# A change to a kernel

A Trainium2 kernel in Tile. Each change is traced through the code before it is run; then its result is given, and at the end why.

## The inputs

From the reference program:

~~~python
D_MODEL = 1024
BATCH = 1
SEQ = 128
DEPTH = 1
DEC_BATCH = 1
DEC_SEQ = 1024
PAST_LEN = 128
GRID_W = 64
POS_BASE = 10000.0
D_SSD = 1024
SSD_HEAD_DIM = 64
SSD_HEADS = D_SSD // SSD_HEAD_DIM
SSD_GROUPS = 2
SSD_HPG = SSD_HEADS // SSD_GROUPS
SSD_STATE = 128
SSD_CONV = 3
SSD_CHUNK = 128
SSD_CONV_DIM = D_SSD + 2 * SSD_GROUPS * SSD_STATE
D_SGU = 1024
SGU_GROUPS = 8
SGU_GROUP_DIM = D_SGU // SGU_GROUPS
SGU_CHUNK = 128
D_FF = 4 * D_MODEL
D_IN_PROJ = D_SSD + SSD_CONV_DIM + 2 * SSD_HEADS + 2 * D_SGU + 2 * D_MODEL
DN_ALPHA = (2.0 * DEPTH) ** 0.25
DN_BETA = (8.0 * DEPTH) ** -0.25
EPS = 1e-5
kernel_name = 'hybrid_ssd_sgu_diffusion_step'
~~~

The reference program's inputs, by name, type and shape:

~~~text
x_prompt: float32 [1, 128, 1024]
x_sample: float32 [1, 1024, 1024]
state_ssd_fwd: float32 [1, 1, 16, 64, 128]
state_ssd_bwd: float32 [1, 1, 16, 64, 128]
c: float32 [1, 1024]
c_ctx: float32 [1024]
w_ada: float32 [1, 1024, 6144]
b_ada: float32 [1, 6144]
w_in: float32 [1, 1024, 6688]
conv_w: float32 [1, 3, 1536]
conv_b: float32 [1, 1536]
dt_bias_fwd: float32 [1, 16]
dt_bias_bwd: float32 [1, 16]
a_log_fwd: float32 [1, 16]
a_log_bwd: float32 [1, 16]
d_skip: float32 [1, 16]
ssd_norm_w: float32 [1, 1024]
sgu_ln_g: float32 [1, 1024]
sgu_ln_b: float32 [1, 1024]
w_spatial: float32 [1, 8, 128, 128]
b_spatial: float32 [1, 8, 128]
w_proj_a: float32 [1, 1024, 1024]
w_proj_b: float32 [1, 1024, 1024]
w_out: float32 [1, 1024, 1024]
ln1_g: float32 [1, 1024]
ln1_b: float32 [1, 1024]
w_ff1: float32 [1, 1024, 4096]
w_ff2: float32 [1, 4096, 1024]
ln2_g: float32 [1, 1024]
ln2_b: float32 [1, 1024]
~~~

## The kernel

This version passes the check below. Parts that the changes do not touch are left out, as marked.

~~~python
from collections import deque
from contextlib import ExitStack
import numpy as np
import concourse.bass as bass
import concourse.tile as tile
from concourse import mybir
from concourse._compat import with_exitstack
F32 = mybir.dt.float32
F32R = mybir.dt.float32r
I32 = mybir.dt.int32
AF = mybir.ActivationFunctionType
ALU = mybir.AluOpType
AX = mybir.AxisListType
ADD, SUB, MUL, MIN, MAX = ALU.add, ALU.subtract, ALU.mult, ALU.min, ALU.max
P = 128
D = 1024
KT = 8
TB = 384
NB = 3
NC = 9
NL = 8
W = NC * P
H = 16
FF = 4096
GRID = 64
ALPHA = 2.0 ** 0.25
EPS = 1e-5
FT = FF // P
@with_exitstack
def tile_trunk(ctx: ExitStack, tc: tile.TileContext, I, O):
    nc = tc.nc
    V, A, G, T = nc.vector, nc.scalar, nc.gpsimd, nc.tensor
    dma = nc.sync.dma_start
    def pool(stack, name, bufs=1, space=None):
        kw = {"reuse_waits": "tile"} if space is None else {"space": space}
        if space == bass.MemoryType.PSUM:
            kw["reuse_waits"] = "tile"
        return stack.enter_context(tc.tile_pool(name=name, bufs=bufs, **kw))
    dram = pool(ctx, "dram", 1, bass.MemoryType.DRAM)
    FB = dram.tile([NC, 2, H, P], F32, name="FB")
    HB = dram.tile([NL, P, D], F32, name="HB")
    GLOG = dram.tile([16, P, W], F32, name="GLOG")
    YZ = dram.tile([KT, P, W], F32, name="YZ")
    XT = dram.tile([KT, P, W], F32, name="XT")
    MB = dram.tile([KT, P, W], F32, name="MB")
    GROW = dram.tile([2, 2, D], F32, name="GROW")
    XP = dram.tile([NL, P, D], F32, name="XP")
    NX = dram.tile([NC, P, D], F32, name="NX")
    HID = dram.tile([FT, P, W], F32, name="HID")
    const = pool(ctx, "const")
    wp = pool(ctx, "wp", 2)
    blk = pool(ctx, "blk")
    NBLK, NBLK2 = 9, 3
    def block(pl, dtype, name, bufs):
        return pl.tile([P, KT, TB], dtype, name=name, tag="blk", bufs=bufs)
    pcol = const.tile([P, 138], F32, name="pcol")
    ident = const.tile([P, P], F32, name="ident")
    modc = [const.tile([P, KT, 2, 2], F32, name=f"mod{i}") for i in range(3)]
# ... lines 59 to 66 left out
    alog = pcol[:, 129:130]
    def split(raw, hi, lo, eng):
        A.activation(hi, raw, AF.Copy)
        if eng is None:
            for e, cs in ((G, slice(0, 512)), (V, slice(512, D))):
                e.tensor_tensor(lo[:, cs], raw[:, cs], hi[:, cs], op=SUB)
        else:
            eng.tensor_tensor(lo, raw, hi, op=SUB)
    def mm3(ps, s, m, first, last):
        T.matmul(ps, s[0], m[0], start=first, stop=False)
        T.matmul(ps, s[0], m[1], start=False, stop=False)
        return T.matmul(ps, s[1], m[0], start=False, stop=last)
    wsrc = []
    for n, src in (("xbc", [I["w_xbc"][i] for i in range(12)]),
                   ("gb", [I["w_gb"][i] for i in range(KT)]), ("ga", [I["w_ga"][i] for i in range(KT)]),
                   ("z", [I["w_z"][i] for i in range(KT)]),
                   ("v", [I["w_v"][i % 8] for i in range(24)]),
                   ("u", [I["w_u"][i] for i in range(KT)]),
                   ("pb", [I["w_proj_b"][i] for i in range(KT)]), ("pa", [I["w_proj_a"][i] for i in range(KT)]),
                   ("out", [I["w_out"][i % 8] for i in range(24)])):
        wsrc += [(n, s) for s in src]
    wsrc += [("ff1", I["w_ff1"][i]) for i in range(FT)]
    state = {"raw": 0, "split": 0, "use": 0}
    raws, pairs = deque(), deque()
    lo_eng = {"eng": lambda i: G}
    behind, FINE = {}, {0: 4, 1: 2}
    ORDERED = mybir.DependencyInfo(mybir.DependencyClass.NoSync, mybir.DependencyReason.DATA)
    def order(ins, first):
        tc.add_manual_dep(ins.ins, first.ins.name, ORDERED, reason="queue order")
    def cuts_of(i):
        n = FINE.get(i, 1)
        return [slice(j * D // n, (j + 1) * D // n) for j in range(n)]
    def more_raw(n):
        while state["raw"] < min(n, len(wsrc)):
            i = state["raw"]
            raw = wp.tile([P, D], F32, name="w_raw", tag="w_raw")
            raws.append(raw)
            for cs in cuts_of(i):
                ins = dma(out=raw[:, cs], in_=wsrc[i][1][:, cs])
            state["last"] = ins
            if i in behind:
                order(ins, behind[i])
            state["raw"] += 1
    def more_split(n):
        while state["split"] < min(n, len(wsrc)):
            i = state["split"]
            raw = raws.popleft()
            if i == 2:
                t = blk.tile([P, 3, D], F32R, name="w_blk", tag="blk", bufs=NBLK)
                hi, lo = t[:, 0, :], t[:, 1, :]
            else:
                hi = wp.tile([P, D], F32R, name="w_hi", tag="w_hi")
                lo = wp.tile([P, D], F32R, name="w_lo", tag="w_lo")
            for cs in cuts_of(i):
                split(raw[:, cs], hi[:, cs], lo[:, cs], lo_eng["eng"](i))
            pairs.append((hi, lo))
            state["split"] += 1
    def take(kind, ahead=1, more=1):
        i = state["use"]
        assert wsrc[i][0] == kind, (wsrc[i][0], kind)
        more_raw(i + ahead + 1)
        more_split(i + 1)
        more_split(i + ahead + 1)
        more_raw(i + ahead + 1 + more)
        state["use"] += 1
        hi, lo = pairs.popleft()
        return hi, lo
    def take_fm(kind, ahead=1, more=1):
        hi, lo = take(kind, ahead, more)
        return hi.rearrange("p (k f) -> p k f", f=P), lo.rearrange("p (k f) -> p k f", f=P)
    def fm_block(pm, w, act, b, evict):
        ps = pm.tile([P, TB], F32, name="mm_ps", tag="mm")
        for k in range(KT):
            done = mm3(ps, (w[0][:, k, :], w[1][:, k, :]), (act[b][0][:, k, :], act[b][1][:, k, :]),
                       k == 0, k == KT - 1)
        state["mm"] = done
        evict(b, ps)
        return done
    def fm_tile(pm, w, act, evict, blocks=range(NB)):
        for b in blocks:
            fm_block(pm, w, act, b, evict)
    def tm_half(pm, kind, act_b, evict, early=None):
        pss = [pm.tile([P, 512], F32, name="mm_ps", tag="mm") for _ in range(3)]
        for kp in range(4):
            hi, lo = take(kind)
            if early and kp == 0:
                early()
            for tt in range(3):
                for kk in range(2):
                    k = 2 * kp + kk
                    ts = slice(tt * P, (tt + 1) * P)
                    ws = slice(kk * 512, (kk + 1) * 512)
                    mm3(pss[tt], (act_b[0][:, k, ts], act_b[1][:, k, ts]), (hi[:, ws], lo[:, ws]),
                        k == 0, k == KT - 1)
        for tt in range(3):
            evict(tt, pss[tt])
    def ln_stats(srcs, pl, st=None, root=False):
        if st is None:
            st = pl.tile([P, 2, 6], F32, name="ln_st", tag="ln_st", bufs=2)
        for i, s in enumerate(srcs):
            V.bn_stats(st[:, i, :], s)
        mv = pl.tile([P, 3], F32, name="ln_mv", tag="ln_mv", bufs=3)
        V.bn_aggr(mv[:, 0:2], st)
        x = mv[:, 1:2]
        V.tensor_scalar(x, x, EPS, None, op0=ADD)
        y = pl.tile([P, 1], F32, name="ln_y", tag="ln_y", bufs=3)
        t = pl.tile([P, 1], F32, name="ln_t", tag="ln_t", bufs=3)
# ... lines 174 to 176 left out
        else:
            V.tensor_scalar(y.bitcast(I32), x.bitcast(I32), 1, None, op0=ALU.logical_shift_right)
            V.tensor_scalar(y.bitcast(I32), y.bitcast(I32), -1, 0x5F3759DF, op0=MUL, op1=ADD)
        for it in range(2 if root else 0, 3):
# ... lines 181 to 184 left out
        return mv
    stA = ExitStack()
    psA = ExitStack()
    pmA = pool(psA, "pmA", 3, bass.MemoryType.PSUM)
    pxA = pool(psA, "pxA", 1, bass.MemoryType.PSUM)
    def aux(shape, name, tag, bufs):
        return pxA.tile(shape, F32, name=name, tag=tag, bufs=bufs)
    bcs = pool(stA, "bcs")
    qp = pool(stA, "qp")
    stC = ExitStack()
    cz = pool(stC, "cz")
    st0 = ExitStack()
    up = pool(st0, "up")
    PARTS = ((1, 0), (4, 3), (2, 5))
    def ada_setup(pl):
        bad = pl.tile([P, KT, 6], F32, name="bad")
        V.tensor_copy(bad, bada)
        for i in (1, 4):
            V.tensor_scalar(bad[:, :, i:i + 1], bad[:, :, i:i + 1], 1.0, None, op0=ADD)
        return bad
    def ada_dots(pair, k, wt, crow, junk, outs):
        for i in range(2):
            for v in range(2):
                V.scalar_tensor_tensor(wt[:, i, :] if v else junk, wt[:, i, :], 1.0, crow[:, v, :], op0=MUL, op1=MUL,
                                       accum_out=outs[:, k, i, v:v + 1])
    def ada_bias(pair, bad):
        for i in range(2):
            c = PARTS[pair][i]
            m = modc[pair][:, :, i, :]
            V.tensor_tensor(m, m, bad[:, :, c:c + 1].broadcast_to([P, KT, 2]), op=ADD)
    ccol = up.tile([P, KT, 32], F32, name="ccol")
    dma(out=ccol, in_=I["ccol"])
    dma(out=pcol, in_=I["pcol"])
    A.activation(ccol, ccol, AF.Silu)
    bad = ada_setup(cz)
    posr = up.tile([P, 4, 16], F32, name="posr")
    posc = up.tile([P, 4, GRID], F32, name="posc")
    spare, halves = [], {}
    def fetch_ada(hf):
        halves[hf] = []
        for kc in range(KT):
            if not spare:
                t = blk.tile([P, 3, D], F32, name="ada_b", tag="blk", bufs=NBLK)
                spare.extend(t[:, j, :] for j in range(3))
            wt = spare.pop(0)
            dma(out=wt, in_=I["w_ada0"][hf, kc])
            halves[hf].append(wt)
    def ada_half(hf, pt):
        for kc in range(KT):
            for q in range(4):
                T.matmul(pt[32 * q:32 * q + 32, 0:256], ccol[:, kc, :], halves[hf][kc][:, q * 256:(q + 1) * 256],
                         start=kc == 0, stop=kc == KT - 1)
        asb = up.tile([P, 256], F32, name="asb", tag="asb", bufs=2)
        A.activation(asb, pt[:, 0:256], AF.Copy)
        tp = pt[:, 256:512].rearrange("p (f c) -> p f c", f=2)
        for f in range(2):
            T.transpose(tp[:, f, :], asb[:, f * P:(f + 1) * P], ident)
        for q in range(4):
            i, k0 = q // 2, 4 * hf + 2 * (q % 2)
            c = PARTS[0][i]
            V.tensor_tensor(modc[0][:, k0:k0 + 2, i, :], tp[:, :, 32 * q:32 * q + 2],
                            bad[:, k0:k0 + 2, c:c + 1].broadcast_to([P, 2, 2]), op=ADD)
    fetched = []
    def fetch(k):
        if k < KT:
            xt = up.tile([P, W], F32, name="xt", tag="xt", bufs=5)
            xdma = dma(out=xt, in_=I["xT"][k])
            for i in BEHIND.get(k, ()):
                behind[i] = xdma
            fetched.append(xt)
    lo_eng["eng"] = lambda i: V
    BEHIND = {3: (2,), KT - 1: (3,)}
    fetch_ada(0)
    dma(out=ident, in_=I["ident"])
    dma(out=posr, in_=I["posr"])
    dma(out=posc, in_=I["posc"])
    fetch(0)
    wdt = up.tile([P, KT, 32], F32, name="wdt")
    dma(out=wdt, in_=I["w_dt"])
    first = [take_fm("xbc", 0, 0), take_fm("xbc", 0, 0)]
    fetch(1)
    fetch_ada(1)
    for k in range(2, 5):
        fetch(k)
    ada_half(0, pmA.tile([P, 512], F32, name="ada_ps", tag="mm"))
    hT = [(block(blk, F32R, f"hTh{b}", NBLK), block(blk, F32R, f"hTl{b}", NBLK)) for b in range(NB)]
    accs = [[pmA.tile([P, TB], F32, name="mm_ps", tag="mm") for _ in range(3)],
            [aux([P, TB], "mm2_ps", "y", 2) for _ in range(2)] + [aux([P, TB], "mm2_ps", "tp", 2)]]
    dtp = aux([P, TB], "dt_ps", "st", 1)
    def product(i, b, k):
        mm3(accs[i][b], (first[i][0][:, k, :], first[i][1][:, k, :]), (hT[b][0][:, k, :], hT[b][1][:, k, :]),
            k == 0, k == KT - 1)
    def mod_cols(k, v):
        return [modc[0][:, k, i, v:v + 1] for i in range(2)]
    def block_products(k, b):
        ht = fetched[k]
        split(ht[:, b * TB:(b + 1) * TB], hT[b][0][:, k, :], hT[b][1][:, k, :], V)
        T.matmul(dtp[32 * b:32 * b + 32, :], wdt[:, k, :], ht[:, b * TB:(b + 1) * TB], start=k == 0, stop=k == KT - 1)
        for i in range(2):
            product(i, b, k)
    for k in range(KT):
        ht = fetched[k]
        if k == 5:
            first.append(take_fm("xbc", 0, 0))
        if k == 2:
            ada_half(1, aux([P, 512], "ada_ps", "tp", 2))
        sc, sh = mod_cols(k, 1)
        A.activation(ht[:, 1024:W], ht[:, 1024:W], AF.Identity, bias=sh, scale=sc)
        sc, sh = mod_cols(k, 0)
        hl = ht[:, 0:1024].rearrange("p (r w) -> p r w", w=GRID)
        if k < 4:
            V.tensor_scalar(posr[:, k, :], posr[:, k, :], sc, sh, op0=MUL, op1=ADD)
# ... lines 297 to 300 left out
        V.scalar_tensor_tensor(hl, hl, sc, pos, op0=MUL, op1=ADD)
        for b in range(NB):
            block_products(k, b)
        fetch(k + 5)
    st0.close()
    st1 = ExitStack()
    cvp = pool(st1, "cvp")
    lo_eng["eng"] = lambda i: G
    QT = qp.tile([P, NC, 4, H], F32, name="QT")
    eal = qp.tile([P, 2, NC, H], F32, name="eal")
    wfb = qp.tile([P, 2, NC, H], F32, name="wfb")
    anc = cvp.tile([P, 1], F32, name="anc")
    A.activation(anc, alog, AF.Exp)
    V.tensor_scalar(anc, anc, -1.0, None, op0=MUL)
    CW = 1154
    R = 32 * NB
    adp = [cvp.tile([P, KT, 2, 2], F32, name=f"adp{i}") for i in range(2)]
    def t1_tile(name):
        return cvp.tile([P, CW], F32, name=name, tag="t1", bufs=5)
    qt, qs = t1_tile("qt"), t1_tile("qs")
    dtv, e1, e2 = (qt[0:R, i * TB:(i + 1) * TB] for i in range(3))
    e3, sf, sb = (qs[0:R, i * TB:(i + 1) * TB] for i in range(3))
    A.activation(dtv, dtp[0:R, :], AF.Identity, bias=dtb[0:R, :])
    late_pe = []
# ... lines 325 to 334 left out
        V.tensor_scalar(e2, e1, 2.0, None, op0=ADD)
        V.reciprocal(e2, e2)
        V.tensor_tensor(e1, e1, e2, op=MUL)
        V.tensor_tensor(e2, e1, e1, op=MUL)
        V.tensor_scalar(e3, e2, 1.0 / 15.0, 1.0 / 13.0, op0=MUL, op1=ADD)
        V.tensor_tensor(e3, e3, e2, op=MUL)
        for n in (11.0, 9.0, 7.0, 5.0, 3.0):
            V.scalar_tensor_tensor(e3, e3, 1.0 / n, e2, op0=ADD, op1=MUL)
        V.scalar_tensor_tensor(e3, e3, 1.0, e1, op0=ADD, op1=MUL)
        V.tensor_scalar(e3, e3, 2.0, None, op0=MUL)
        V.scalar_tensor_tensor(dtv, dtv, 0.0, e3, op0=MAX, op1=ADD)
        V.tensor_scalar(e1, dtv, anc[0:R, 0:1], None, op0=MUL)
        V.tensor_tensor_scan(sf, masks[0], e1, 0.0, op0=MUL, op1=ADD)
# ... lines 348 to 353 left out
        for src, r0, nr, q in ((dtv, 0, 2, 0), (sf, 0, 1, 2), (sb, 1, 1, 3)):
# ... lines 355 to 371 left out
    BT = bcs.tile([P, 2, W], F32, name="BT")
    CT = bcs.tile([P, 2, W], F32, name="CT")
    Bk = bcs.tile([P, NC, 2 * P], F32, name="Bk")
    for n, ft in enumerate((8, 9, 10, 11, 0, 1, 2, 3, 4, 5, 6, 7)):
        w = take_fm("xbc") if n > 2 else first[n]
        if ft == 0:
            X = [blk.tile([P, 3, D], F32, name=f"X{b}", tag="blk", bufs=NBLK) for b in range(NB)]
        cv = cvp.tile([P, CW + 2], F32, name="cv", tag="cv", bufs=3)
# ... lines 380 to 382 left out
        def ev_x(b, ps):
            if b < 2:
                A.activation(cv[:, 1 + b * TB:1 + (b + 1) * TB], ps, AF.Copy)
            else:
                A.activation(cv[:, 769:1025], ps[:, 0:256], AF.Copy)
                A.activation(cv[:, 1027:1155], ps[:, 256:384], AF.Copy)
# ... lines 389 to 398 left out
        t1 = t1_tile("t1")
        w0, w1, w2 = (conv_wc[i][:, ft:ft + 1] for i in range(3))
# ... lines 401 to 422 left out
        if n >= 4:
            half, hs = n // 4 - 1, slice((n // 4 - 1) * 512, n // 4 * 512)
            if n % 4 == 0:
                crow = cvp.tile([P, 2, 512], F32, name="crow", tag="crow")
# ... lines 427 to 439 left out
    mlu = sp.tile([P, 2, P], F32, name="mlu")
    dma(out=mlu, in_=I["mlu"])
    def xch(c):
        return X[c // 3][:, c % 3, :]
    def load_state(src):
        hs = sp.tile([P, D], F32, name="hst", tag="hst", bufs=2)
        dma(out=hs, in_=src)
        return hs
    def xweight(c, d, g):
        xw = sp.tile([P, 8, 64], F32, name="xw", tag="xw", bufs=2)
        V.tensor_tensor(xw, xch(c)[:, g * 512:(g + 1) * 512].rearrange("p (h e) -> p h e", e=64),
                        wfb[:, d, c, g * 8:g * 8 + 8].unsqueeze(2).broadcast_to([P, 8, 64]), op=MUL)
        return xw
    paced = []
    def advance(hs, c, d, xws):
        new = sp.tile([P, D], F32, name="hst", tag="hst", bufs=2)
# ... lines 456 to 468 left out
        dma(out=HB[c], in_=hb)
        if c > 0:
            hb = advance(hb, c, 1, [xweight(c, 1, g) for g in range(2)])
    for d in range(2):
        for g in range(2):
# ... lines 474 to 477 left out
            fs = sp.tile([P, 4, P], F32, name="fs", tag="xw", bufs=2)
# ... lines 479 to 481 left out
    hf = load_state(I["h0_f"])
    LEAD = 8
    for at, c in enumerate([NL] + list(range(NL))):
        lat = c < NL
        if lat:
            hbc = [sp.tile([P, 512], F32, name="hbc", tag="hbc", bufs=2) for _ in range(2)]
# ... lines 488 to 493 left out
        cbL = sp.tile([P, 2, P], F32, name="cbL", tag="cbL", bufs=1)
        cbU = sp.tile([P, 2, P], F32, name="cbU", tag="cbU", bufs=1)
        V.tensor_tensor(cbL, cbp, mlu[:, 0:1, :].broadcast_to([P, 2, P]), op=MUL)
        V.tensor_tensor(cbU, cbp, mlu[:, 1:2, :].broadcast_to([P, 2, P]), op=MUL)
        for g in range(2):
            yp = aux([P, 4, P], "y_ps", "y", 2)
            for hh in range(2):
                h0 = g * 8 + hh * 4
                Fb = sp.tile([P, 4, P], F32, name="Fb", tag="Fb", bufs=3)
                Bb = sp.tile([P, 4, P], F32, name="Bb", tag="Bb", bufs=3)
# ... lines 504 to 506 left out
                if lat:
                    Ef = sp.tile([P, 4, P], F32, name="Ef", tag="Ef", bufs=2)
                    A.activation(Ef, Fb, AF.Exp)
                cbD = sp.tile([P, 4, P], F32, name="cbD", tag="cbD", bufs=2)
# ... lines 511 to 525 left out
                for qq in range(2):
# ... lines 527 to 530 left out
                    for n, (lhs, l0, rhs) in enumerate(terms):
                        for i in range(2):
                            j = 2 * qq + i
                            ins = T.matmul(yp[64 * i:64 * i + 64, q, :], lhs[:, l0 + 64 * j:l0 + 64 * j + 64], rhs[:, j, :],
                                           start=n == 0, stop=n == len(terms) - 1)
                            if n == i == qq == 0:
                                e = 4 * at + 2 * g + hh
                                paced.append((ins, LEAD * (e + 1) // 4 if at == 0 else
                                              LEAD + (e - 3) * (6 * KT - LEAD) // 32))
                A.activation(xch(c)[:, (g * 4 + hh * 2) * P:(g * 4 + hh * 2 + 2) * P],
                             yp[:, 2 * hh:2 * hh + 2, :].rearrange("p a b -> p (a b)"), AF.Copy)
        if c < NL - 1:
            hf = advance(hf, c, 0, xws)
    blocks_done = []
    for kind, g0 in (("gb", 8), ("ga", 0)):
        for ft in range(KT):
            w = take_fm(kind)
            def ev_g(b, ps):
                gt = sp.tile([P, TB], F32, name="gt", tag="gt", bufs=2)
                A.activation(gt, ps, AF.Copy)
                dma(out=GLOG[g0 + ft][:, b * TB:(b + 1) * TB], in_=gt)
            for b in range(NB):
                blocks_done.append(fm_block(pmA, w, hT, b, ev_g))
    for ins, n in paced:
        order(ins, blocks_done[max(0, n - 1)])
    psA.close()
    stA.close()
    psB = ExitStack()
    pmB = pool(psB, "pmB", 6, bass.MemoryType.PSUM)
    pxB = pool(psB, "pxB", 2, bass.MemoryType.PSUM)
    stB = ExitStack()
    blk2 = pool(stB, "blk2")
    stU = ExitStack()
    tR = pool(stU, "tR")
    stT = ExitStack()
    blk3 = pool(stT, "blk3")
    tB = pool(stT, "tB")
    lo_eng["eng"] = lambda i: G if wsrc[i][0] == "v" else V
    stZ = ExitStack()
    zp = pool(stZ, "zp")
    ones = zp.tile([P, P], F32, name="ones")
    V.memset(ones, 1.0)
    bad = ada_setup(zp)
    crow = blk2.tile([P, 3, D], F32, name="crow2", tag="blk", bufs=NBLK2)
    dma(out=crow[:, 0:2, :], in_=I["crow"].partition_broadcast(P))
    A.activation(crow[:, 0:2, :], crow[:, 0:2, :], AF.Silu)
    ssq = [zp.tile([P, TB], F32, name=f"ssq{b}", tag=f"ssq{b}") for b in range(NB)]
    for q in range(KT):
        w = take_fm("z")
        def ev_z(b, ps):
            zs = tB.tile([P, TB], F32, name="zs", tag="ta", bufs=2)
            A.activation(zs, ps, AF.Silu)
            y = X[b][:, :, q * P:(q + 1) * P]
            xt = zp.tile([P, TB], F32, name="xs", tag="tc", bufs=2)
# ... lines 585 to 590 left out
            else:
                sq = zp.tile([P, TB], F32, name="sq", tag="tb", bufs=2)
                G.tensor_tensor(sq.rearrange("p (c i) -> p c i", i=P), y, y, op=MUL)
                V.tensor_tensor(ssq[b], ssq[b], sq, op=ADD)
        fm_tile(pmB, w, hT, ev_z)
        wt = blk2.tile([P, 2, D], F32, name="ada_w", tag="blk", bufs=NBLK2)
        dma(out=wt, in_=I["w_ada"][1, q])
        ada_dots(2, q, wt, crow[:, 0:2, :], crow[:, 2, :], modc[2])
    ada_bias(2, bad)
    for i in range(2):
        tp = pxB.tile([16, P], F32, name="gr_ps", tag="aux")
        gsb = zp.tile([P, 2, KT], F32, name="gsb", tag="gsb")
        V.tensor_copy(gsb.rearrange("p v k -> p k v"), modc[2][:, :, i, :])
        T.transpose(tp, gsb.rearrange("p v k -> p (v k)"), ident)
        gr = zp.tile([16, P], F32, name="gr", tag="gr")
        A.activation(gr, tp, AF.Copy)
        dma(out=GROW[i].rearrange("v (k f) -> (v k) f", f=P), in_=gr)
    rs = tR.tile([P, W], F32, name="rs")
    for b in range(NB):
        ps = pxB.tile([P, TB], F32, name="rs_ps", tag="aux")
        T.matmul(ps, ones, ssq[b], start=True, stop=True)
# ... lines 612 to 614 left out
        V.reciprocal(r, r)
    stZ.close()
    Vh = [blk2.tile([P, 3, D], F32, name=f"V{b}", tag="blk", bufs=NBLK2) for b in range(NB)]
    for b in range(NB):
        for half in range(2):
            def ev_v(tt, ps):
                A.activation(Vh[b][:, tt, half * 512:(half + 1) * 512], ps, AF.Gelu)
                if half == 1:
                    v = Vh[b][:, tt, :]
                    mv = ln_stats([v[:, 0:512], v[:, 512:1024]], tB)
                    V.tensor_scalar(v, v, mv[:, 0:1], mv[:, 1:2], op0=SUB, op1=MUL)
            tm_half(pmB, "v", hT[b], ev_v)
    stS = ExitStack()
    sg = pool(stS, "sg")
    ones = sg.tile([P, P], F32, name="ones2")
    V.memset(ones, 1.0)
    WsT = sg.tile([P, 8, P], F32, name="WsT")
    Ag = sg.tile([P, 8, P], F32, name="Ag")
    dma(out=WsT, in_=I["w_spT"])
    dma(out=Ag.rearrange("p g i -> p (g i)"), in_=I["b_spatial"].rearrange("g i -> (g i)").partition_broadcast(P))
    for g0 in range(0, 8, 4):
        tp = pxB.tile([P, 4, P], F32, name="rw_ps", tag="aux")
        T.matmul(tp, ones, WsT[:, g0:g0 + 4, :], start=True, stop=True)
        for g in range(4):
            V.scalar_tensor_tensor(Ag[:, g0 + g, :], tp[:, g, :], lnb_c[:, g0 + g:g0 + g + 1], Ag[:, g0 + g, :],
                                   op0=MUL, op1=ADD)
    yb32 = [None, blk.tile([P, KT, TB], F32, name="yb1", tag="blk", bufs=NBLK),
            blk3.tile([P, KT, TB], F32, name="yb2")]
    ybp = [(block(blk, F32R, "ybh0", NBLK), block(blk, F32R, "ybl0", NBLK)), None, None]
    for g in range(KT):
        w = take_fm("u")
        def ev_u(b, ps):
            sps = pxB.tile([P, 3, P], F32, name="s_ps", tag="aux")
            for cc in range(3):
                ins = T.matmul(sps[:, cc, :], Vh[b][:, cc, g * P:(g + 1) * P], WsT[:, g, :], start=True, stop=True)
                if cc == 0:
                    order(ins, state["mm"])
            ug = tB.tile([P, TB], F32, name="ug", tag="ta", bufs=2)
            A.activation(ug, ps, AF.Gelu)
            sl = tB.tile([P, 3, P], F32, name="sl", tag="tb", bufs=2)
# ... lines 655 to 657 left out
            if b == 0:
                V.tensor_tensor(sl, sl, ug, op=MUL)
                split(sl, ybp[0][0][:, g, :], ybp[0][1][:, g, :], V)
            else:
                V.tensor_tensor(yb32[b][:, g, :], sl, ug, op=MUL)
        fm_tile(pmB, w, hT, ev_u)
    stS.close()
    for b in (1, 2):
        ybp[b] = (block(blk, F32R, f"ybh{b}", NBLK), block(blk, F32R, f"ybl{b}", NBLK))
    def yb_pair(b):
        for k in range(KT):
            split(yb32[b][:, k, :], ybp[b][0][:, k, :], ybp[b][1][:, k, :], V if k % 2 else G)
    def six(name):
        t = [block(blk, F32R, f"{name}{i}", NBLK) if i < 3 else block(blk2, F32R, f"{name}{i}", NBLK2)
             for i in range(6)]
        return [(t[2 * b], t[2 * b + 1]) for b in range(NB)]
    yb_pair(1)
    yb_pair(2)
    stT.close()
    stM = ExitStack()
    tM = pool(stM, "tM")
    def gate_in(row, b):
        gt = tM.tile([P, TB], F32, name="gin", tag="gin", bufs=3)
        dma(out=gt, in_=GLOG[row][:, b * TB:(b + 1) * TB])
        A.activation(gt, gt, AF.Sigmoid)
        return gt
    yap = six("ya")
    def ya_pair(k):
        for b in range(NB):
            yt = tM.tile([P, TB], F32, name="yt", tag="yt", bufs=3)
            dma(out=yt, in_=YZ[k][:, b * TB:(b + 1) * TB])
            G.tensor_scalar(yt, yt, normw_c[:, k:k + 1], 0.0, op0=MUL, op1=ADD)
            split(yt, yap[b][0][:, k, :], yap[b][1][:, k, :], V if b == 1 else G)
    def ev_b_of(ft):
        def ev_b(b, ps):
            gt = gate_in(8 + ft, b)
            V.tensor_tensor(gt, ps, gt, op=MUL)
            dma(out=MB[ft][:, b * TB:(b + 1) * TB], in_=gt)
        return ev_b
    w0, w1 = take_fm("pb"), take_fm("pb", 0)
    for b in range(NB):
        fm_block(pmB, w0, ybp, b, ev_b_of(0))
        fm_block(pmB, w1, ybp, b, ev_b_of(1))
    for ft in range(2, KT):
        w = take_fm("pb")
        fm_tile(pmB, w, ybp, ev_b_of(ft))
        ya_pair(ft - 2)
    ya_pair(KT - 2)
    ya_pair(KT - 1)
    def add_pos(c):
        r = tM.tile([P, D], F32, name="xr", tag="xr", bufs=2)
        dma(out=r, in_=I["x_sample"][c * P:(c + 1) * P, :])
        pr = tM.tile([P, 512], F32, name="pr", tag="pr", bufs=2)
        for j in range(2):
            dma(out=pr[64 * j:64 * j + 64, :], in_=I["embr"][2 * c + j].partition_broadcast(64))
        G.tensor_tensor(r[:, 0:512], r[:, 0:512], pr, op=ADD)
        V.tensor_tensor(r[:, 512:1024], r[:, 512:1024], embc, op=ADD)
        dma(out=XP[c], in_=r)
    embc = tM.tile([P, 512], F32, name="embc")
    for j in range(2):
        dma(out=embc[64 * j:64 * j + 64, :], in_=I["embc"])
    mp = [(block(blk, F32R, f"mh{b}", NBLK), block(blk, F32R, f"ml{b}", NBLK)) for b in range(NB)]
    for ft in range(KT):
        w = take_fm("pa")
        def ev_a(b, ps):
            gt = gate_in(ft, b)
            mb = tM.tile([P, TB], F32, name="mb", tag="mb", bufs=2)
            dma(out=mb, in_=MB[ft][:, b * TB:(b + 1) * TB])
            G.tensor_tensor(gt, gt, rs[:, b * TB:(b + 1) * TB], op=MUL)
            V.tensor_tensor(gt, ps, gt, op=MUL)
            V.tensor_tensor(gt, gt, mb, op=ADD)
            split(gt, mp[b][0][:, ft, :], mp[b][1][:, ft, :], V)
        fm_tile(pmB, w, yap, ev_a)
        add_pos(ft)
    stM.close()
    stU.close()
    lo_eng["eng"] = lambda i: V
    stO = ExitStack()
    tO = pool(stO, "tO")
    g1 = [tO.tile([P, D], F32, name=f"g1_{v}") for v in range(2)]
    S2 = tO.tile([P, KT, 2], F32, name="S2")
    H2 = tO.tile([P, KT, 2], F32, name="H2")
    l1 = tO.tile([P, 2, KT], F32, name="l1")
    dma(out=l1, in_=I["l1c"])
    V.tensor_tensor(S2, modc[1][:, :, 0, :], l1[:, 0, :].unsqueeze(2).broadcast_to([P, KT, 2]), op=MUL)
    V.tensor_tensor(H2, modc[1][:, :, 0, :], l1[:, 1, :].unsqueeze(2).broadcast_to([P, KT, 2]), op=MUL)
    V.tensor_tensor(H2, H2, modc[1][:, :, 1, :], op=ADD)
    h2 = six("h2")
    for b in range(NB):
        xr = []
        def load_xr():
            loads = [dma(out=g1[b], in_=GROW[0, b].partition_broadcast(P))] if b < 2 else []
            for c in range(3 * b, 3 * b + 3):
                r = tO.tile([P, D], F32, name="xr", tag="xr", bufs=4)
                loads.append(dma(out=r, in_=XP[c] if c < NL else I["x_prompt"]))
                xr.append(r)
            for ins in loads:
                order(ins, state["last"])
        for half in range(2):
            def ev_o(tt, ps):
                c = 3 * b + tt
                v = 0 if c < NL else 1
                hs = slice(half * 512, (half + 1) * 512)
                t = tO.tile([P, 512], F32, name="ot", tag="ot", bufs=2)
                V.tensor_tensor(t, ps, g1[v][:, hs], op=MUL)
                V.scalar_tensor_tensor(xr[tt][:, hs], xr[tt][:, hs], ALPHA, t, op0=MUL, op1=ADD)
                if half == 0:
                    return
                r = xr[tt]
                mv = ln_stats([r[:, 0:512], r[:, 512:1024]], tO)
                A.activation(r, r, AF.Identity, bias=mv[:, 2:3], scale=mv[:, 1:2])
                dma(out=NX[c], in_=r)
                for hf in range(2):
                    tp = pxB.tile([P, 4, P], F32, name="h2_ps", tag="aux")
                    ht = tO.tile([P, 4, P], F32, name="h2t", tag="h2t", bufs=2)
                    for a in range(4):
                        k = hf * 4 + a
                        T.transpose(tp[:, a, :], r[:, k * P:(k + 1) * P], ident)
                    for a in range(4):
                        k = hf * 4 + a
                        if a % 2:
                            A.activation(ht[:, a, :], tp[:, a, :], AF.Identity, bias=H2[:, k, v:v + 1],
                                         scale=S2[:, k, v:v + 1])
                        else:
                            V.tensor_scalar(ht[:, a, :], tp[:, a, :], S2[:, k, v:v + 1], H2[:, k, v:v + 1],
                                            op0=MUL, op1=ADD)
                    split(ht, h2[b][0][:, hf * 4:hf * 4 + 4, tt * P:(tt + 1) * P],
                          h2[b][1][:, hf * 4:hf * 4 + 4, tt * P:(tt + 1) * P], G)
            tm_half(pmB, "out", mp[b], ev_o, load_xr if half == 0 else None)
    stO.close()
    tF = pool(stB, "tF")
    def ev_h_of(ft):
        def ev_h(b, ps):
            rl = tF.tile([P, 512], F32, name="rl", tag="rl", bufs=2)[:, 0:TB]
            A.activation(rl, ps, AF.Relu)
            V.tensor_tensor(rl, rl, rl, op=MUL)
            dma(out=HID[ft][:, b * TB:(b + 1) * TB], in_=rl)
        return ev_h
    w0, w1 = take_fm("ff1"), take_fm("ff1", 0)
    for bs in ((0, 1), (2,)):
        fm_tile(pmB, w0, h2, ev_h_of(0), bs)
        fm_tile(pmB, w1, h2, ev_h_of(1), bs)
    NF, NW = 8, 4
    steps = [(b, ft) for b in range(NB) for ft in range(FT)]
    loaded, ready, thirds = deque(), deque(), {F32: deque(), F32R: deque()}
    def piece(dtype):
        if not thirds[dtype]:
            t = blk.tile([P, 3, D], dtype, name="w2", tag="blk", bufs=NBLK)
            thirds[dtype].extend(t[:, j, :] for j in range(3))
        return thirds[dtype].popleft()
    def load2(n):
        if state["load2"] == len(steps) or state["load2"] >= n:
            return
        b, ft = steps[state["load2"]]
        w = piece(F32)
        dma(out=w, in_=I["w_ff2"][ft * P:(ft + 1) * P, :])
        h = tF.tile([P, TB], F32, name="hraw", tag="hraw", bufs=NW)
        dma(out=h, in_=HID[ft][:, b * TB:(b + 1) * TB])
        loaded.append((w, h))
        state["load2"] += 1
    def split2():
        if loaded:
            w, h = loaded.popleft()
            hl = piece(F32R), piece(F32R)
            split(w, hl[0], hl[1], V)
            hh = tF.tile([P, 2, TB], F32R, name="hid", tag="hid", bufs=NF + 1)
            split(h, hh[:, 0, :], hh[:, 1, :], V)
            ready.append((hl, hh))
    state["load2"] = 0
    for ft in range(2, FT):
        w = take_fm("ff1")
        fm_tile(pmB, w, h2, ev_h_of(ft))
    load2(1)
    load2(2)
    split2()
    rows = {}
    for n, (tag, src) in {"g": ("w_hi", I["ln1_g"]), "b": ("w_lo", I["ln1_b"]), "g2s": ("w_hi", GROW[1, 0]),
                          "g2p": ("w_lo", GROW[1, 1]), "lg": ("w_raw", I["ln2_g"]),
                          "lb": ("w_raw", I["ln2_b"])}.items():
        rows[n] = wp.tile([P, D], F32, name=f"row_{n}", tag=tag)
        dma(out=rows[n], in_=src.partition_broadcast(P))
    for n in ("g", "b"):
        V.tensor_scalar(rows[n], rows[n], ALPHA, None, op0=MUL)
    xa = [blk2.tile([P, 3, D], F32, name=f"xa{b}", tag="blk", bufs=NBLK2) for b in range(NB)]
    def residual(c):
        t = xa[c // 3][:, c % 3, :]
        dma(out=t, in_=NX[c])
        V.tensor_tensor(t, t, rows["g"], op=MUL)
        V.tensor_tensor(t, t, rows["b"], op=ADD)
    def final_add(c, col, n, ps):
        g2 = rows["g2s" if c < NL else "g2p"]
        r = xa[c // 3][:, c % 3, :]
        cs = slice(col, col + n)
        t = tF.tile([P, 512], F32, name="ft", tag="rl", bufs=2)[:, 0:n]
        V.tensor_tensor(t, ps, g2[:, cs], op=MUL)
        V.tensor_tensor(r[:, cs], r[:, cs], t, op=ADD)
    def final_norm(c, step=512, direct=0, share=(V, V)):
        r = xa[c // 3][:, c % 3, :]
        out = O[1][c * P:(c + 1) * P, :] if c < NL else O[0]
        mv = ln_stats([r[:, i:i + step] for i in range(0, D, step)], tF,
                      tF.tile([P, 4, 6], F32, name="st4", tag="rl", bufs=2) if step == 256 else None, c >= 6)
        for lo, hi, mul, add in ((direct or 512, D, G, share[1]), (0, direct or 512, share[0], V)):
            s = slice(lo, hi)
            if direct and lo == 0:
                V.scalar_tensor_tensor(r[:, s], r[:, s], mv[:, 0:1], rows["lg"][:, s], op0=SUB, op1=MUL)
                V.scalar_tensor_tensor(r[:, s], r[:, s], mv[:, 1:2], rows["lb"][:, s], op0=MUL, op1=ADD)
            else:
                A.activation(r[:, s], r[:, s], AF.Identity, bias=mv[:, 2:3], scale=mv[:, 1:2])
                mul.tensor_tensor(r[:, s], r[:, s], rows["lg"][:, s], op=MUL)
                add.tensor_tensor(r[:, s], r[:, s], rows["lb"][:, s], op=ADD)
            if direct:
                dma(out=out[:, s], in_=r[:, s])
        if not direct:
            dma(out=out, in_=r)
    def cuts(c):
        return ((0, 512), (512, 768), (768, D)) if c == NC - 1 else ((0, 512), (512, D))
    def banks(b):
        order_of = iter({0: "mmmmmm", 1: "aammmm", 2: "mmaammm"}[b])
        ps = {}
        for tt in range(3):
            for lo_c, hi_c in cuts(3 * b + tt):
                pl, tag = (pmB, "mm") if next(order_of) == "m" else (pxB, "aux")
                ps[tt, lo_c] = pl.tile([P, 512], F32, name="ff_ps", tag=tag)[:, 0:hi_c - lo_c]
        return ps
    def ff2(ps, tt, lo_c, hi_c, ft, w, hh):
        ts, cs = slice(tt * P, (tt + 1) * P), slice(lo_c, hi_c)
        mm3(ps[tt, lo_c], (hh[:, 0, ts], hh[:, 1, ts]),
            (w[0][:, cs], w[1][:, cs]), ft == 0, ft == FT - 1)
    LNORM = {6: (G, V), 7: (G, G)}
    for b in range(NB):
        ps = banks(b)
        for ft in range(FT - (NF if b == NB - 1 else 0)):
            load2(b * FT + ft + NW)
            split2()
            w, hh = ready.popleft()
            for tt in range(3):
                for lo_c, hi_c in cuts(3 * b + tt):
# ... lines 895 to 899 left out
        if b < NB - 1:
            for tt in range(3):
                for lo_c, hi_c in cuts(3 * b + tt):
                    final_add(3 * b + tt, lo_c, hi_c - lo_c, ps[tt, lo_c])
    while loaded or state["load2"] < len(steps):
        load2(len(steps))
        split2()
    for tt in range(3):
        c = 6 + tt
        for lo_c, hi_c in cuts(c):
            for i, (w, hh) in enumerate(ready):
                ff2(ps, tt, lo_c, hi_c, FT - NF + i, w, hh)
            final_add(c, lo_c, hi_c - lo_c, ps[tt, lo_c])
        if tt == 2:
            final_norm(c, 256, 768, (V, V))
        else:
            final_norm(c, 512, 0, LNORM[c])
    stB.close()
    psB.close()
_INS = ['x_prompt', 'x_sample', 'b_spatial', 'ln1_g', 'ln1_b', 'ln2_g', 'ln2_b']
_OUTS = [(P, D), (NL * P, D), (H, 64, P), (H, 64, P)]
def _shape_constants():
# ... lines 922 to 924 left out
    def emb(n):
        a = np.arange(n, dtype=f)[:, None] * omega
        return np.concatenate([np.sin(a), np.cos(a)], axis=-1).astype(f)
    er, ec = emb(NL * P // GRID), emb(GRID)
    up = np.triu(np.ones((P, P), f))
    return {
        "ident": np.eye(P, dtype=f), "mlu": np.stack([up, up.T], axis=1), "embr": er, "embc": ec,
        "posr": er.T.reshape(4, P, -1).transpose(1, 0, 2), "posc": ec.T.reshape(4, P, -1).transpose(1, 0, 2),
    }
def _layout(inputs):
    a = {n: np.asarray(v) if n == "c_ctx" else np.asarray(v)[0] for n, v in inputs.items()}
    g = {n: a[n] for n in _INS}
    def fm(w):
        return w.reshape(KT, P, -1, P).transpose(2, 1, 0, 3).reshape(-1, P, D)
    def tm(w):
        return w.reshape(4, 2, P, 2, 512).transpose(3, 0, 2, 1, 4).reshape(8, P, D)
# ... lines 941 to 944 left out
    cols = [np.tile(np.concatenate([a[f"{n}_fwd"], a[f"{n}_bwd"]]), 4) for n in ("dt_bias", "a_log")]
# ... lines 946 to 966 left out
def build(inputs):
    import concourse.bacc as bacc
    nc = bacc.Bacc("TRN2", target_bir_lowering=False, num_devices=1)
    arrays, I = {}, {}
    for name, a in _layout(inputs).items():
        arrays[f"in_{name}_dram"] = a
        I[name] = nc.dram_tensor(f"in_{name}_dram", a.shape, mybir.dt.from_np(a.dtype), kind="ExternalInput").ap()
    O = [nc.dram_tensor(f"out_{i}_dram", s, F32, kind="ExternalOutput").ap() for i, s in enumerate(_OUTS)]
    with tile.TileContext(nc, schedule_with_timeline_sim=True) as tc:
        tile_trunk(tc, I, O)
    return nc, arrays
def kernel(**inputs):
    from concourse.bass_utils import run_bass_kernel_spmd
    nc, arrays = build(inputs)
    r = run_bass_kernel_spmd(nc, [arrays], core_ids=[0])
    o = [r.results[0][f"out_{i}_dram"] for i in range(len(_OUTS))]
    return (o[0].reshape(1, P, D), o[1].reshape(1, NL * P, D), o[2].reshape(1, 1, H, 64, P),
            o[3].reshape(1, 1, H, 64, P))
~~~

## The check

Each version is built for the chip and then run in the instruction-level simulator with its race detector on. The run must end, and the outputs must be finite and agree with the reference within bounds. A version can fail by a data race, a semaphore race, a deadlock, NaN or inf, wrong values, a read of memory that it has not written, or a refusal by the build. The simulator fills memory that was never written with NaN and refuses most reads of bytes that still belong to an earlier tile. Tile gives a tile its slot at its first write; tiles of one tag take their slots in the order in which the code first writes them, while other ready work may be reordered; a deadlock over slots is found when the kernel is built.

## Change 1, to the kernel above

~~~diff
--- before.py
+++ after.py
@@ -85,9 +85,10 @@
                    ("pb", [I["w_proj_b"][i] for i in range(KT)]), ("pa", [I["w_proj_a"][i] for i in range(KT)]),
                    ("out", [I["w_out"][i % 8] for i in range(24)])):
         wsrc += [(n, s) for s in src]
+    FF0 = len(wsrc)
     wsrc += [("ff1", I["w_ff1"][i]) for i in range(FT)]
     state = {"raw": 0, "split": 0, "use": 0}
-    raws, pairs = deque(), deque()
+    raws, pairs, raw_of = deque(), deque(), {}
     lo_eng = {"eng": lambda i: G}
     behind, FINE = {}, {0: 4, 1: 2}
     ORDERED = mybir.DependencyInfo(mybir.DependencyClass.NoSync, mybir.DependencyReason.DATA)
@@ -120,6 +121,7 @@
             for cs in cuts_of(i):
                 split(raw[:, cs], hi[:, cs], lo[:, cs], lo_eng["eng"](i))
             pairs.append((hi, lo))
+            raw_of[i] = raw
             state["split"] += 1
     def take(kind, ahead=1, more=1):
         i = state["use"]
@@ -742,8 +744,29 @@
     V.tensor_tensor(S2, modc[1][:, :, 0, :], l1[:, 0, :].unsqueeze(2).broadcast_to([P, KT, 2]), op=MUL)
     V.tensor_tensor(H2, modc[1][:, :, 0, :], l1[:, 1, :].unsqueeze(2).broadcast_to([P, KT, 2]), op=MUL)
     V.tensor_tensor(H2, H2, modc[1][:, :, 1, :], op=ADD)
-    h2 = six("h2")
+    h2f = [blk2.tile([P, KT, TB], F32, name=f"h2f{b}", tag="blk", bufs=NBLK2) for b in range(2)]
+    quad = {(r, b): h2f[b][:, 4 * r:4 * r + 4, :] for r in range(2) for b in range(2)}
+    X, h_first = {}, {}
+    def operand(name, src):
+        t = blk.tile([P, 2, 4, TB], F32R, name=f"x{name}", tag="blk", bufs=NBLK)
+        split(src, t[:, 0], t[:, 1], V)
+        X[name] = (t[:, 0], t[:, 1])
+    def combos(b):
+        q11, q21, q12, q22 = quad[0, 0], quad[1, 0], quad[0, 1], quad[1, 1]
+        if b == 0:
+            operand("11", q11)
+            operand("21", q21)
+            return
+        operand("22", q22)
+        V.tensor_tensor(q11, q12, q11, op=SUB)
+        V.tensor_tensor(q12, q22, q12, op=SUB)
+        V.tensor_tensor(q22, q22, q11, op=SUB)
+        V.tensor_tensor(q21, q22, q21, op=SUB)
+        for name, q in (("t4", q21), ("t2", q22), ("t3", q12), ("t1", q11)):
+            operand(name, q)
     for b in range(NB):
+        if b == 2:
+            h2b = [blk2.tile([P, KT, TB], F32R, name=f"h2{n}", tag="blk", bufs=NBLK2) for n in ("h", "l")]
         xr = []
         def load_xr():
             loads = [dma(out=g1[b], in_=GROW[0, b].partition_broadcast(P))] if b < 2 else []
@@ -769,10 +792,12 @@
                 dma(out=NX[c], in_=r)
                 for hf in range(2):
                     tp = pxB.tile([P, 4, P], F32, name="h2_ps", tag="aux")
-                    ht = tO.tile([P, 4, P], F32, name="h2t", tag="h2t", bufs=2)
+                    ts = slice(tt * P, (tt + 1) * P)
+                    ht = tO.tile([P, 4, P], F32, name="h2t", tag="h2t", bufs=2) if b == 2 else quad[hf, b][:, :, ts]
                     for a in range(4):
                         k = hf * 4 + a
-                        T.transpose(tp[:, a, :], r[:, k * P:(k + 1) * P], ident)
+                        ins = T.transpose(tp[:, a, :], r[:, k * P:(k + 1) * P], ident)
+                        h_first.setdefault((c, hf), ins)
                     for a in range(4):
                         k = hf * 4 + a
                         if a % 2:
@@ -781,22 +806,100 @@
                         else:
                             V.tensor_scalar(ht[:, a, :], tp[:, a, :], S2[:, k, v:v + 1], H2[:, k, v:v + 1],
                                             op0=MUL, op1=ADD)
-                    split(ht, h2[b][0][:, hf * 4:hf * 4 + 4, tt * P:(tt + 1) * P],
-                          h2[b][1][:, hf * 4:hf * 4 + 4, tt * P:(tt + 1) * P], G)
+                    if b == 2:
+                        split(ht, h2b[0][:, hf * 4:hf * 4 + 4, ts], h2b[1][:, hf * 4:hf * 4 + 4, ts], V)
             tm_half(pmB, "out", mp[b], ev_o, load_xr if half == 0 else None)
+        if b < 2:
+            combos(b)
     stO.close()
+    stW = ExitStack()
+    tW = pool(stW, "tW")
+    NP = FT // 2
+    S_HOME = [blk if p % 2 else blk2 for p in range(NP - 2)] + [blk, blk2]
+    low, high = slice(0, 512), slice(512, D)
+    def sums(p):
+        r0, r1 = raw_of.pop(FF0 + 2 * p), raw_of.pop(FF0 + 2 * p + 1)
+        pl = S_HOME[p]
+        t3 = pl.tile([P, 3, 2, 512], F32R, name="S", tag="blk", bufs=NBLK if pl is blk else NBLK2)
+        t4 = tW.tile([P, 2, 512], F32R, name="S4", tag="S4", bufs=2)
+        ops = [t3[:, 0], t3[:, 1], t3[:, 2], t4]
+        f = [tW.tile([P, 512], F32, name=f"sum{i}", tag="sum", bufs=4) for i in range(4)]
+        V.tensor_tensor(f[1], r1[:, low], r1[:, high], op=ADD)
+        V.tensor_tensor(f[2], f[1], r0[:, low], op=SUB)
+        V.tensor_tensor(f[3], r0[:, low], r1[:, low], op=SUB)
+        V.tensor_tensor(f[0], r0[:, high], f[2], op=SUB)
+        for t, src in zip(ops, (f[2], f[3], f[1], f[0])):
+            split(src, t[:, 0, :], t[:, 1, :], V)
+        return [(t[:, 0, :], t[:, 1, :]) for t in ops]
+    def half_product(s, x, cs=slice(0, 512)):
+        ps = pmB.tile([P, TB], F32, name="mm_ps", tag="mm")
+        for k in range(4):
+            ks = slice(cs.start + k * P, cs.start + (k + 1) * P)
+            done = mm3(ps, (s[0][:, ks], s[1][:, ks]), (X[x][0][:, k, :], X[x][1][:, k, :]), k == 0, k == 3)
+        return ps, done
+    def temp(name, bufs=1):
+        return tW.tile([P, TB], F32, name=name, tag=name, bufs=bufs)
+    def keep(ft, b, src):
+        t = temp("sq", 3)
+        if b == 2:
+            A.activation(t, src, AF.Relu)
+            V.tensor_tensor(t, t, t, op=MUL)
+        else:
+            V.scalar_tensor_tensor(t, src, 0.0, src, op0=MAX, op1=MUL)
+        dma(out=HID[ft][:, b * TB:(b + 1) * TB], in_=t)
+    def combine(op, x, y, name="cc"):
+        t = temp(name, 2)
+        V.tensor_tensor(t, x, y, op=op)
+        return t
+    def direct(ft, w):
+        fm_block(pmB, [x.rearrange("p (k f) -> p k f", f=P) for x in w], [None, None, h2b], 2,
+                 lambda b, ps: keep(ft, b, ps))
+    def next_pair(p, f):
+        if p < NP:
+            nxt.append(take("ff1", 0, 1 - f))
+            if f == 1:
+                S.append(sums(p))
+                more_raw(state["use"] + 1)
+    nxt, S = [], deque()
+    next_pair(0, 0)
+    next_pair(0, 1)
+    for p in range(NP):
+        (f0, f1), nxt = nxt, []
+        s2, s3, s1, s4 = S.popleft()
+        ft = 2 * p
+        p1, e1 = half_product(f0, "11")
+        k1 = temp("k1")
+        A.activation(k1, p1, AF.Copy)
+        p2, e2 = half_product(f0, "21", high)
+        keep(ft, 0, combine(ADD, p2, k1))
+        if p:
+            direct(ft, f0)
+            next_pair(p + 1, 0)
+        p4, e4 = half_product(f1, "t4", high)
+        if p:
+            direct(ft + 1, f1)
+            next_pair(p + 1, 1)
+        p6, e6 = half_product(s2, "t2")
+        u2 = combine(ADD, p6, k1, "u2")
+        p7, e7 = half_product(s3, "t3")
+        u3 = combine(ADD, p7, u2, "u3")
+        c21 = combine(SUB, u3, p4)
+        keep(ft + 1, 0, c21)
+        p5, e5 = half_product(s1, "t1")
+        keep(ft + 1, 1, combine(ADD, p5, u3))
+        u5 = combine(ADD, p5, u2, "u5")
+        p3, e3 = half_product(s4, "22")
+        keep(ft, 1, combine(ADD, p3, u5))
+        if not p:
+            for c, after in ((6, (e4, e6)), (7, (e7, e5)), (8, (e3, e3))):
+                for hf in range(2):
+                    order(h_first[c, hf], after[hf])
+            direct(ft, f0)
+            next_pair(p + 1, 0)
+            direct(ft + 1, f1)
+            next_pair(p + 1, 1)
+    stW.close()
     tF = pool(stB, "tF")
-    def ev_h_of(ft):
-        def ev_h(b, ps):
-            rl = tF.tile([P, 512], F32, name="rl", tag="rl", bufs=2)[:, 0:TB]
-            A.activation(rl, ps, AF.Relu)
-            V.tensor_tensor(rl, rl, rl, op=MUL)
-            dma(out=HID[ft][:, b * TB:(b + 1) * TB], in_=rl)
-        return ev_h
-    w0, w1 = take_fm("ff1"), take_fm("ff1", 0)
-    for bs in ((0, 1), (2,)):
-        fm_tile(pmB, w0, h2, ev_h_of(0), bs)
-        fm_tile(pmB, w1, h2, ev_h_of(1), bs)
     NF, NW = 8, 4
     steps = [(b, ft) for b in range(NB) for ft in range(FT)]
     loaded, ready, thirds = deque(), deque(), {F32: deque(), F32R: deque()}
@@ -824,9 +927,6 @@
             split(h, hh[:, 0, :], hh[:, 1, :], V)
             ready.append((hl, hh))
     state["load2"] = 0
-    for ft in range(2, FT):
-        w = take_fm("ff1")
-        fm_tile(pmB, w, h2, ev_h_of(ft))
     load2(1)
     load2(2)
     split2()
~~~

### Trace

1. The hunks in order:
- `FF0`, `raw_of`: `w_raw` tiles (pool `wp`, 2 slots) stay live until `sums`.
- `six("h2")` goes; `h2f` (2 tiles, `blk2`), `operand` (7 tiles, `blk`), `combos` come; `X` is rebound.
- `h2b` (2 tiles, `blk2`) at b == 2; `ht` becomes a `quad` view for b < 2; `h_first` records transposes; the split moves from G to V.
- New pool `tW` after `stO.close()`: `S4`, `sum`, `k1`, `cc`, `sq`, `u2`, `u3`, `u5`; `S` tiles in `blk`/`blk2`; seven products on tag `mm`; six manual `order` edges.
- The old ff1 loops and `ev_h_of` go, with their `rl` waits and `HID` writes.

2. Is the algebra right? A11, A12 are `f0` low and high; A21, A22 are `f1` low and high. `f[1]`=A21+A22=S1, `f[2]`=S1−A11=S2, `f[3]`=A11−A21=S3, `f[0]`=A12−S2=S4. The zip order `(f[2], f[3], f[1], f[0])` matches `s2, s3, s1, s4`. In `combos(1)`: q11=B12−B11=T1, q12=B22−B12=T3, q22=B22−T1=T2, q21=T2−B21=T4, with x11, x21, x22 split before the overwrites. Outputs: (ft,0)=P1+P2, (ft+1,0)=U3−P4, (ft+1,1)=U3+P5, (ft,1)=U2+P5+P3. This is the Winograd form; all 32×3 `HID` blocks are written, block 2 by `direct`.

3. Names and operands. `xch` and `ev_z` last use the old `X` before the rebinding. `quad[hf, b][:, :, ts]` is written for tt = 0..2 and hf = 0..1 before `combos(b)`. Every `combine` has exactly one PSUM input, which the Trainium skill, "PSUM — Partial Sum Buffer", gives as the VectorE maximum. `keep` for b < 2 computes max(x,0)·x from SBUF, equal to relu squared. No GpSimd instruction gains a PSUM operand.

4. `blk`, 9 slots of 12288 B; `operand` tiles are 2·4·384·4 = 12288 B and `t3` is 3·2·512·4 = 12288 B. After b=0: `mp[1]`, `mp[2]` (4) + x11, x21 = 6. After b=1: `mp[2]` (2) + 7 operands = 9. After b=2: 7, two free. `S_HOME` puts p = 1, 3, …, 13, 14 in `blk`; S13 and S14 overlap and take both free slots. Nothing exceeds nine.

5. `blk2`, 3 slots. `h2h` takes the third slot; `h2l` waits for an `h2f` tile, freed by `combos(1)`. S0 is first written after `h2l`, whose first write follows transpose (6,0), ordered after `e4`. `e4` needs only `f1` and `t4`, so the tag order alone is acyclic. S2 is written in trip 1 after `e5` of trip 0 frees S0; S15 reuses S12's slot.

6. `w_raw`, `w_hi`, `w_lo`. The last "out" take fetches raw FF0 and FF0+1: two slots. `more_raw(state["use"] + 1)` fetches FF0+2 after `sums(0)` is traced. In trip 7, `next_pair(8, 0)` splits into the slot that `direct(ft, f0)` has just released. At p = 15 `if p < NP` stops the takes. `mm`: at most p4, a `direct` tile and a few short-lived products among 6 slots.

7. Space per partition. `wp` 6×4096 = 24576; `blk` 110592; `blk2` 36864; printed `const` 552+512+384 = 1448; sum 173480. `tW`: `S4` 8192, `sum` 8192, twelve 1536 B slots 18432, total 34816. Together 208296 against about 208 KiB = 212992 (the Trainium skill, "SBUF — State Buffer"). The passing `tF` holds 4096+6144+27648 = 37888 in the same place, so `tW` fits by itself.

8. Does `tW` fit beside `tO`? `tO`: `g1` 8192, `S2`/`H2`/`l1` 192, `xr` 16384, `ot` 4096, `h2t` 4096, statistics a few hundred: about 33000. Room is about 212,800 − 173480, about 39,300, and 33000 + 34816 = 67816. At least 28 KB of `tW` lies on `tO` bytes, and `pool` sets `"reuse_waits": "tile"`, so such a `tW` tile is written only after the `tO` tiles under it are released.

9. Which `tO` tiles do the new edges hold? `order(h_first[c, hf], after[hf])` delays `T.transpose(tp[:, a, :], r[:, k * P:(k + 1) * P], ident)`:
- `xr` of c=6 lives until after `e6`, c=7 until after `e5`, c=8 until after `e3`.
- `S2`, `H2` and both `h2t` slots are used for c=8, so after `e3`.
That is 12288 B of `xr`, 4096 B of `h2t` and 128 B of columns, spread through `tO`.

10. What do those matmuls need from `tW`? `e6` needs `s2`, from `f[2]` and `f[1]`: two `sum` slots at once. `e7` needs `f[3]`. `e3` needs an `S4` slot, `f[0]` beside `f[2]`, and, as the seventh `mm` tile, a released product, which takes `k1` or `cc`. The edges point from tiles of a closed pool to tiles of its successor, and the reuse waits point the other way. The removed loop had no such edges: `rl` simply waited for the `tO` tiles under it.

11. Do the bytes collide? The Trainium skill does not say how a pool lays out its tags. In order of declaration from a common base: `tO` has `g1` at 0–8192, `S2`/`H2`/`l1` to about 8384, `xr` slots from 8384, 12480, 16576, 20672. Nine `xr` tiles rotating over four slots put c=6, 7, 8 in slots 2, 3, 0. `tW` has `S4` at 0–8192 (over `g1`, free), `sum` slots at 8192, 10240, 12288, 14336, `k1` at 16384. `sum` slots 0–2 overlap `S2`/`H2` or the `xr` of c=8 (8384–12480). One slot remains, over c=5. `f[1]` can be written; `f[2]` cannot. The chain: `f[2]` waits for `xr` of c=8, which waits for transposes after `e3`, which waits for `s4`, from `f[0]`, from `f[2]`. No printed line breaks it. A layout that places `sum`, one `S4` slot and `k1` wholly on `g1`, `ot`, the one free `xr` slot or the spare tail would escape.

12. Remaining places. `HID` reads in `load2` follow the traced writes, and Tile orders them. `rows` takes `w_hi`, `w_lo`, `w_raw` after trip 15; `xa` takes `blk2` after `h2b` and S15 are released; `piece` starts with the one slot freed by S13. Lines of `ln_stats` and of the ff2 loop are left out. The hi/lo split is kept on every combined operand, so rounding should grow only modestly.

13. Weighing. Values, operand rules, tag counts and total space close. The open fault is the cycle of steps 8–11: the overlap of `tW` with `tO` is forced by the byte count, and the edges hold half of `tO` behind products fed from `tW`. The exact collision depends on placement, so it is probable, not certain; it would be met at build, before any value is compared. Should the placement be favourable, the version would likely pass, the riskiest access being the first write of S0, closed by the edge to `e4`. The forecast is a deadlock found at build.

Verdict before the run: it deadlocks (chance of passing: 36 in 100).

### Result

The version deadlocked.

~~~text
DeadlockException: Deadlock detected!
Tile w_raw_10690 (needed by I-10691, InstDMACopy from kernel.py::106) is waiting for a slot of tag 'w_raw' (without tag= or offset=, a tile's tag is its name) of pool 'wp' (bufs=2); all of that tag's slots are held by w_raw_10473, w_raw_10497.
If the tiles on a line above must be live at the same time, raise bufs= for their tag or give some of them another tag.
  line 1080, in kernel: nc, arrays = build(inputs)
  line 1075, in build: with tile.TileContext(nc, schedule_with_timeline_sim=True) as tc:
~~~

## Trying a fix

Steps 8 to 11 found this: `w_raw_10690`, the fetch of FF0+2, needs one of the two slots held by `w_raw_10473` and `w_raw_10497` (FF0, FF0+1), which only `sums(0)` releases. The edges must end at `e1`, `e2`, `e4`, which need no `tW` tile; `tW` cannot fit beside `tO`.

~~~diff
--- before.py
+++ after.py
@@ -892,5 +892,5 @@
         keep(ft, 1, combine(ADD, p3, u5))
         if not p:
-            for c, after in ((6, (e4, e6)), (7, (e7, e5)), (8, (e3, e3))):
+            for c, after in ((6, (e1, e1)), (7, (e2, e2)), (8, (e4, e4))):
                 for hf in range(2):
                     order(h_first[c, hf], after[hf])
~~~

Every `tW` tile may wait for `tO`, and `tO` now waits at most for `e4`, which needs `f0`, `f1`, three `mm` tiles and operands made before `tW` opens. The graph is then acyclic, and no byte or slot count changes. The transposes come earlier, but `h2l` still waits only for `combos(1)`. What remains is a fault in the later trips or in the left-out ff2 lines that this deadlock hid; recounted tags make that unlikely. Chance of passing: 80 in 100.

The patched version passed the check.

The run confirms that ending the six edges at `e1`, `e2` and `e4` cures the deadlock; the version was not run on a chip. Later placement of six transposes behind `e3` to `e7` is given up. "must end" is too strict: it is enough that no product named by an edge waits, through a `tW` tile or otherwise, for a transpose that an edge holds. Steps 8 to 11 found the cycle through `sums(0)`, but they name no `w_raw` tile; that link comes from the message. "`h2l` still waits only for `combos(1)`" is false: its first write also follows transpose (6,0), now behind `e1`.

## Why change 1 failed

The deciding rule is in the code: `pool` passes `"reuse_waits": "tile"`, so a tile of a later pool that lies on bytes of a closed one waits for the tiles there to be released. An edge that makes such a release wait for work fed from the waiting tile closes a cycle.

Before the change `tF` followed `tO` in the same way, but no edge held a `tO` tile behind work that needed `tF`. Which tiles collide is not shown.

The build stops here.

On a chip. The build stops while the instructions are being ordered, so no program exists and nothing reaches a chip.

The trace in hindsight. Steps 8 to 10 decided it, and their byte counts recompute correctly. One phrase in step 10 is false: "takes `k1` or `cc`". Every release among p1, p2, p4, p6, p7 and p5 passes through `k1`; `cc` alone frees nothing.

Step 11 rested on a guessed layout. The result settles that placement did not escape, but not which tiles collide. Step 6 counted the two `w_raw` slots correctly without seeing that the report would surface there. It is wrong that the last "out" take fetches both raws: each such take loads the raw two places ahead, so the take before the last fetches `FF0` and the last fetches only `FF0+1`. The trace named no second fault, and none appeared; the slot plan of steps 4 and 5 stands in the patched version.

To carry over. When manual order edges delay instructions that use tiles of a closed pool behind later work, list the tiles that work needs from the pool opened next and add up the bytes. If the pool opened next lies on bytes of the closed pool, a cycle is possible: with `"reuse_waits": "tile"` it closes where a tile that the work needs lies on bytes of a tile that an edge holds. The message may report it at a tag further downstream.
